# A change to a kernel

A Trainium2 kernel in raw Bass. Each change is traced through the code before it is run; then its result is given, and at the end why.

## The inputs

From the reference program:

~~~python
D_MODEL = 1024
BATCH = 1
SEQ = 512
DEPTH = 2
DEC_BATCH = 1
DEC_SEQ = 32
PAST_LEN = 256
CHUNK = 64
QBLK = 128
RBLK = 16
N_AB = (DEPTH + 1) // 2
N_CD = DEPTH // 2
A_HEADS = 4
A_DK = 128
A_DV = 128
B_HEADS = 4
B_DK = 64
B_DV = 128
B_GATE_RANK = 16
B_GATE_NORM = 16.0
C_HEADS = 8
C_HD = 64
D_HEADS = 8
D_KV_HEADS = 2
D_HD = 64
IDX_HEADS = 4
IDX_DIM = 64
IDX_TOPK_MAX = 256
IDX_SCALE = (IDX_DIM ** -0.5) * (IDX_HEADS ** -0.5)
FFN_HIDDEN = ((8 * D_MODEL // 3 + 255) // 256) * 256
AB_SIZES = (A_HEADS * A_DK, A_HEADS * A_DK, A_HEADS * A_DV, A_HEADS * A_DV,
            B_HEADS * B_DK, B_HEADS * B_DK, B_HEADS * B_DV, B_HEADS * B_DV, B_GATE_RANK)
AB_IN = sum(AB_SIZES)
AB_MIX = A_HEADS * A_DV + B_HEADS * B_DV
CD_SIZES = (C_HEADS * C_HD, C_HEADS * C_HD, C_HEADS * C_HD, C_HEADS,
            D_HEADS * D_HD, D_KV_HEADS * D_HD, D_KV_HEADS * D_HD, IDX_HEADS * IDX_DIM, IDX_DIM, IDX_HEADS)
CD_IN = sum(CD_SIZES)
F32 = jnp.float32
def setup_inputs(seed: int = 0) -> dict:
    key = jax.random.key(seed)
    ks = iter(jax.random.split(key, 32))
    def nrm(shape, scale=1.0, offset=0.0):
        return offset + scale * jax.random.normal(next(ks), shape, dtype=F32)
    return {
        'x_prompt': nrm((BATCH, SEQ, D_MODEL)),
        'x_sample': nrm((DEC_BATCH, DEC_SEQ, D_MODEL)),
        'state_hgrn': nrm((N_AB, DEC_BATCH, A_HEADS, A_DK, A_DV), 0.5),
        'state_gla': nrm((N_AB, DEC_BATCH, B_HEADS, B_DK, B_DV), 1.0),
        'cache_fox_k': nrm((N_CD, DEC_BATCH, PAST_LEN, C_HEADS, C_HD)),
        'cache_fox_v': nrm((N_CD, DEC_BATCH, PAST_LEN, C_HEADS, C_HD)),
        'cache_fox_logf': jax.nn.log_sigmoid(nrm((N_CD, DEC_BATCH, PAST_LEN, C_HEADS), 0.5, 2.0)),
        'cache_dsa_k': nrm((N_CD, DEC_BATCH, PAST_LEN, D_KV_HEADS, D_HD)),
        'cache_dsa_v': nrm((N_CD, DEC_BATCH, PAST_LEN, D_KV_HEADS, D_HD)),
        'cache_dsa_ik': nrm((N_CD, DEC_BATCH, PAST_LEN, IDX_DIM)),
        'norm_mix': nrm((DEPTH, D_MODEL), 0.05, 1.0),
        'norm_ffn': nrm((DEPTH, D_MODEL), 0.05, 1.0),
        'norm_final': nrm((D_MODEL,), 0.05, 1.0),
        'ab_w_in': nrm((N_AB, D_MODEL, AB_IN), D_MODEL ** -0.5),
        'ab_w_out': nrm((N_AB, AB_MIX, D_MODEL), AB_MIX ** -0.5),
        'hgrn_lb_logits': nrm((N_AB + 1, A_HEADS * A_DK), 0.5),
        'hgrn_gnorm': nrm((N_AB, A_DV), 0.05, 1.0),
        'gla_w_gk': nrm((N_AB, B_GATE_RANK, B_HEADS * B_DK), B_GATE_RANK ** -0.5),
        'gla_b_gk': nrm((N_AB, B_HEADS * B_DK), 0.1),
        'gla_gnorm': nrm((N_AB, B_DV), 0.05, 1.0),
        'cd_w_in': nrm((N_CD, D_MODEL, CD_IN), D_MODEL ** -0.5),
        'cd_w_out': nrm((N_CD, CD_MIX, D_MODEL), CD_MIX ** -0.5),
        'fox_f_bias': nrm((N_CD, C_HEADS), 0.1, 2.0),
        'ffn_w_in': nrm((DEPTH, D_MODEL, 2 * FFN_HIDDEN), D_MODEL ** -0.5),
        'ffn_w_out': nrm((DEPTH, FFN_HIDDEN, D_MODEL), FFN_HIDDEN ** -0.5),
    }
def setup_inputs(seed=0):
    import zlib
    import numpy as np
    out = dict(_drawn_inputs(seed))
    spreads = {}
    factors = {}
    for name, (base, spread) in spreads.items():
        noise = np.random.default_rng([zlib.crc32(name.encode()), seed]).standard_normal(out[name].shape)
        drawn = base * np.exp(spread * noise) if base else spread * noise
        out[name] = __import__('jax').numpy.asarray(drawn.astype(out[name].dtype))
    for name, factor in factors.items():
        out[name] = (out[name] * factor).astype(out[name].dtype)
    return out
~~~

## The kernel

This version passes the check below. Parts that the changes do not touch are left out, as marked.

~~~python
from contextlib import ExitStack
import concourse.bass as bass
from concourse import mybir
ALU = mybir.AluOpType
ACT = mybir.ActivationFunctionType
F32 = mybir.dt.float32
F32R = mybir.dt.float32r
BF16 = mybir.dt.bfloat16
U32 = mybir.dt.uint32
AX_X = mybir.AxisListType.X
P = 128
SLOTS = 4
# ... lines 13 to 15 left out
        self.eng, self.sem, self.n = eng, sem, 0
# ... lines 17 to 23 left out
def build(nc, I, O):
    D = I["x_prompt"].shape[2]
    TP = I["x_prompt"].shape[1]
    TS = I["x_sample"].shape[1]
    T = TP + TS
    KT = D // P
    NT = TP // P
    HALF = T // 2
    AH, ADK, ADV = I["state_hgrn"].shape[2:]
    BH, BDK, BDV = I["state_gla"].shape[2:]
    PAST, CH, HD = I["cache_fox_k"].shape[2:]
# ... lines 35 to 40 left out
    BLK = 32
    MID = BLK // 2 - 1
    NB = TP // BLK
# ... lines 44 to 70 left out
    OFG = DKV * HD + 4 * IDX + IDX + 4
    TBW = OFG + CH
# ... lines 73 to 78 left out
            plan.append(cols(w, k, 2, c0, n))
    units = [("b", t) for t in range(BH // 2)] + [("a", u) for u in range(AH)]
    NU = len(units)
# ... lines 82 to 88 stand in the diff
        order.append(len(plan))
        plan.append(cols(w_ab, 0, KT, c0, P))
    def plan_key(u):
        if u < NU:
            kind, i = units[u]
            if kind == "b":
                order.append(("gk", u))
# ... lines 96 to 102 left out
    C_BV = len(plan)
# ... lines 104 to 110 left out
        for e, c0 in enumerate([AG + i * P] if kind == "a" else [BG + 2 * i * P, BG + (2 * i + 1) * P]):
# ... lines 112 to 126 left out
    C_M1 = len(plan)
# ... lines 128 to 130 left out
    C_CK = [len(plan) + t for t in range(4)]
    for t in range(4):
        plan.append(cols(w_cd, 0, KT, CK + t * P, P))
    C_CQ = []
    for t in range(4):
        if t == 2:
            C_CV = len(plan)
# ... lines 138 to 147 left out
    for m in range(KT):
        ch = [(whole, (KT, P), slice(0, 4), w_cdo[0:4 * P, m * P:(m + 1) * P].rearrange("(k p) n -> p k n", p=P))]
        for g in range(2):
            r0 = 4 * P + g * 4 * HD
            ch.append((slice(g * HD, g * HD + HD), (KT, P), slice(4, 8),
                       w_cdo[r0:r0 + 4 * HD, m * P:(m + 1) * P].rearrange("(k p) n -> p k n", p=HD)))
# ... lines 154 to 158 left out
    use = [0] * SLOTS
    for c, ch in enumerate(plan):
# ... lines 161 to 167 stand in the diff
            jof[c] = jof[c0]
    with ExitStack() as ctx:
        def sb(name, shape, dt=F32):
            return ctx.enter_context(nc.sbuf_tensor(name, shape, dt))
        sems = {}
        def sem(name):
            if name not in sems:
                sems[name] = ctx.enter_context(nc.semaphore(name))
            return sems[name]
        xT = sb("xT", [P, KT, T])
        xh, xl = sb("x_hi", [P, KT, T], F32R), sb("x_lo", [P, KT, T], F32R)
# ... lines 179 to 189 stand in the diff
        used = [0]
        def area(n):
# ... lines 192 to 194 left out
        raw_landed = [sem(f"raw_landed{s}") for s in range(SLOTS)]
        hi_done, lo_done, chunk_done = sem("hi_done"), sem("lo_done"), sem("chunk_done")
        job_done = sem("job_done")
        pair_free = [sem("pair_free0"), sem("pair_free1")]
        dve_s, act_s, pe_s, pool_s = sem("dve_s"), sem("act_s"), sem("pe_s"), sem("pool_s")
        s_par, s_const = sem("s_par"), sem("s_const")
# ... lines 201 to 206 stand in the diff
        o_hi, o_lo = sem("o_hi"), sem("o_lo")
        x_turned, y_turned, y_ready = sem("x_turned"), sem("y_turned"), sem("y_ready")
        s_out = sem("s_out")
        rows, prow = [], {}
        for names, src, n in [(("mix0", "mix1"), I["norm_mix"], 8), (("ffn0", "ffn1"), I["norm_ffn"], 8), (("final",), I["norm_final"], 8),
                              (("lb0", "lb1"), I["hgrn_lb_logits"], 4), (("ga",), I["hgrn_gnorm"], 1), (("gb",), I["gla_gnorm"], 1),
                              (("bgk",), I["gla_b_gk"], 2)]:
            at = sum(r[1] for r in rows)
            for j, name in enumerate(names):
                prow[name] = at + j * n
            src = src.rearrange("l (k p) -> (l k) p", p=P) if len(src.shape) == 2 else src.rearrange("(k p) -> k p", p=P)
            rows.append((src, n * len(names)))
        NPR = sum(r[1] for r in rows)
        def pc(name, k=0):
# ... lines 221 to 226 stand in the diff
        par_in = arena[0:NPR, 6000:6000 + P]
        NR = 4
# ... lines 229 to 231 left out
        rstd = sb("rstd", [P, T])[:, :]
        rcol = small[:, 44:44 + NT + 1]
# ... lines 234 to 245 left out
        def wait_freed(eng, c, it=0):
            eng.wait_ge(frees(c), jof[c] // 2 + 1 + 2 * it)
# ... lines 248 to 260 left out
        rst = area((NB + 1) * ADV).rearrange("p (n v) -> p n v", n=NB + 1)
# ... lines 262 to 264 left out
        m0_only = sb("m0_only", [P, BH * BDK + P + T // 2])[:, :]
        wgk = m0_only[0:RANK, 0:BH * BDK]
        matt = m0_only[:, BH * BDK:BH * BDK + P]
        smask = m0_only[:, BH * BDK + P:BH * BDK + P + T // 2].bitcast(BF16)
        cm = small[:, 1:25]
# ... lines 270 to 276 stand in the diff
        r_kt, r_ktm, r_att, r_attm, r_w, r_r, r_intra, r_o, r_ors, r_tm, r_ot, m0_out = (sem(n) for n in (
            "keys_turned", "keys_copied", "att_done", "att_masked", "update_done", "state_done", "intra_done", "o_done",
            "o_rstd", "o_normed", "o_turned", "m0_out"))
        rss = [small[:, 101 + 5 * e:106 + 5 * e] for e in range(2)]
# ... lines 281 to 327 left out
        SW = TBW - DKV * HD
        stage = x_area[:, PAST + 3 * T:PAST + 3 * T + (NT + 1) * SW].rearrange("p (i n) -> p i n", i=NT + 1)
        at = PAST + 3 * T + (NT + 1) * SW
# ... lines 331 to 337 left out
        s_m1in, s_m1c, c_turned, c_out, m1_out = (sem(n) for n in ("m1_in", "m1_const", "cache_turned", "cache_taken", "m1_out"))
        tb_out, i_turned, i_out, lf_biased, lf_abs, lf_ready, lf_turned, lf_out, cp_done = (sem(n) for n in (
            "tb_taken", "idx_turned", "idx_taken", "lf_biased", "lf_abs", "lf_ready", "lf_turned", "lf_taken", "cp_done"))
        sc_done, sc_relu, sc_acc, cv_out, k_turned, k_taken = (sem(n) for n in (
            "score_done", "score_relu", "score_added", "cv_taken", "k_turned", "k_taken"))
        at_m, at_l, at_mx, at_e, at_r, at_p, at_t, at_v, at_h, at_o = (sem(n) for n in (
            "att_masks", "att_logits", "att_max", "att_exp", "att_rec", "att_probs", "att_turned", "att_values",
# ... lines 345 to 350 stand in the diff
        NX = len(groups)
        NS = NX // 2
# ... lines 353 to 355 left out
        def _(sp):
            def load(c, it=0, at=None):
                if c >= SLOTS or not isinstance(it, int):
                    sp.wait_ge(lo_done, c - SLOTS + 1 + 4 * it)
                for parts, shape, sub, src in plan[c]:
                    v = raw[parts, c % SLOTS, 0:shape[0] * shape[1]].rearrange("p (k n) -> p k n", k=shape[0])
                    v = v[:, sub, :] if isinstance(sub, slice) else v[:, sub[0], sub[1]]
                    sp.dma_start(v, src if at is None else at).then_inc(raw_landed[c % SLOTS], 16)
# ... lines 364 to 374 left out
            for i in range(NT):
                sp.dma_start(x_in[:, i, :], I["x_prompt"][0, i * P:(i + 1) * P, :]).then_inc(x_landed[i], 16)
# ... lines 377 to 404 left out
        def _(pool):
# ... lines 406 to 456 left out
            for c in range(C_M1, C_O1 + LEAD):
                lo(c)
                if c - LEAD in C_CK + C_CQ:
# ... lines 460 to 462 left out
                    pool.tensor_tensor(tile, tile, rstd[:, :], ALU.mult).then_inc(k_scaled, 1)
# ... lines 464 to 468 left out
        def _(act):
            ch = Chain(act, act_s)
            def hi(c, it=0):
# ... lines 472 to 477 left out
                act.activation(wh[:, s, :], raw[:, s, :], ACT.Copy).then_inc(hi_done, 1)
            def first_x():
# ... lines 480 to 483 left out
                for k in (0, 2):
                    act.wait_ge(x_turned, k + 1)
                    act.activation(xT[:, k, 0:TP], ps[:, 4 + k, :], ACT.Copy).then_inc(xc_act, 1)
                act.wait_ge(s_part, 2)
                for k in range(KT):
                    if k in (0, 2):
                        act.wait_ge(xc_act, k // 2 + 1)
                    act.wait_ge(xc_dve, X_COPIED[k])
# ... lines 492 to 503 stand in the diff
            def rms(n, b=6):
                act.wait_ge(s_ss, n + 1)
                act.wait_ge(s_const, 3)
                if n < 4:
                    ch.link(act.activation(two(rstd), ps[:, b:b + 2, 0:HALF], ACT.Ln, bias=eps_c, scale=1.0 / D))
                    act.activation(rstd, rstd, ACT.Exp, scale=-0.5).then_inc(s_rs, 1)
                if n in (0, 2, 4):
                    key = "norm" if n else "norm0"
                    for m, i0, i1 in token_tiles:
                        ins = act.activation(rcol[0:m, i0:i1], ps[0:m, b, HALF + i0:HALF + i1], ACT.Ln if n < 4 else ACT.Sqrt,
                                             bias=eps_c[0:m], scale=1.0 / D)
                    ins.then_inc(frees(key) if n < 4 else s_rt, 1)
                    if n == 4:
                        return
                    wait_freed(act, key)
                    for m, i0, i1 in token_tiles:
                        ins = act.activation(rcol[0:m, i0:i1], rcol[0:m, i0:i1], ACT.Exp, scale=-0.5)
                    ins.then_inc(s_rt, 1)
                    act.wait_ge(s_rt, n // 2 + 1)
            def next_x(n, c0, m):
                wait_freed(act, c0 + m)
                if n < 4:
                    act.activation(xh[:, m, :], xT[:, m, :], ACT.Copy, scale=pc(norm_names[n], m)).then_inc(s_nh, 1)
                if m >= 3:
                    act.wait_ge(s_acc, (KT - 1) * n + m - 2)
                act.activation(acc if m == 0 else sq2[:, m % 2, :], xT[:, m, :], ACT.Square).then_inc(s_sq, 1)
            def ffn_part(l, cb, itp, hx, n, last=False):
                with act.Fori(0, n // 2) as i:
                    it = itp + i
                    for k in range(4):
# ... lines 534 to 537 left out
                        else:
                            wait_freed(act, cb + k, it)
                            act.activation(oh[:, bass.ds(i * 2 + k // 2, 1), :], fh[:, k // 2:k // 2 + 1, :],
                                           ACT.Copy).then_inc(f_hi, 1)
# ... lines 542 to 560 left out
            def key_gates(u):
# ... lines 562 to 565 left out
                if kind == "a":
# ... lines 567 to 569 left out
                    act.activation(t2, t2, ACT.Ln).then_inc(u_act, 1)
                else:
                    act.wait_ge(gk_done, i + 1)
                    ch.link(act.activation(two(t1), pair(("gk", u)), ACT.Abs, bias=pc("bgk", i)))
                    ch.link(act.activation(t1, t1, ACT.Exp, scale=-1.0))
                    act.activation(t1, t1, ACT.Ln, bias=ones[:, 0:1]).then_inc(u_act, 1)
            def decays(u):
                kind, a0, d0 = units[u][0], UA[u], UD[u]
# ... lines 578 to 584 stand in the diff
            def query_gate(u):
                ahead(c_query[u])
                if units[u][0] == "a":
                    wait_done(act, c_query[u])
                    act.activation(two(t4), pair(c_query[u]), ACT.Sigmoid).then_inc(u_act, 1)
# ... lines 590 to 596 left out
            def turned_keys(u):
# ... lines 598 to 603 left out
                act.activation(ktm[0:TS, NT, :], ps[0:TS, 5, 2 * P:3 * P], ACT.Copy).then_inc(r_ktm, 1)
            def states(u):
                kind, i, hs, s0 = unit(u)
                act.wait_ge(state_final, 2 * (u + 1))
                for ko, kz, vc, hd in hs:
                    for out, n in (("p_", NB - 1), ("s_", NB)):
                        dst = O[out + "hgrn"][0, 0, hd] if kind == "a" else O[out + "gla"][0, 0, hd - AH]
                        act.dma_start(dst, rst[ko:ko + kz, n, :]).then_inc(m0_out, 16)
            def head_out(u, e):
# ... lines 613 to 621 left out
                for m, i0, i1 in token_tiles:
                    r = rss[e][0:m, i0:i1]
                    ins = act.activation(r, r, ACT.Sqrt, bias=eps_c[0:m], scale=1.0 / ADV)
                ins.then_inc(r_ors, 1)
            def head_hi(u, e):
# ... lines 627 to 644 stand in the diff
            act.activation(two(lrT), ps[0:RANK, jl:jl + 2, 0:HALF], ACT.Copy).then_inc(frees(C_LR), 1)
            key_gates(0)
            query_gate(0)
            decays(0)
            take_values(C_BV, AH * ADV)
# ... lines 650 to 672 left out
            def take(c, dst, scale=1.0):
                ahead(c)
                wait_done(act, c)
                act.activation(dst.rearrange("p (h t) -> p h t", h=2), pair(c), ACT.Copy, scale=scale).then_inc(frees(c), 1)
# ... lines 677 to 697 left out
            def attention(dsa):
# ... lines 699 to 707 left out
                def copy_turned(s):
# ... lines 709 to 714 left out
                    if tiles is None:
                        act.activation(pt[0][:, 0:2 * P], b[:, 0:2 * P], ACT.Copy)
                        act.activation(pt[0][0:TS, 2 * P:3 * P], b[0:TS, 2 * P:3 * P], ACT.Copy).then_inc(at_c[0], 1)
                    else:
                        n = tiles[-1][1] + tiles[-1][2]
                        act.activation(pt[0][:, 0:n], b[:, 0:n], ACT.Copy).then_inc(at_c[0], 1)
                def outputs(x):
# ... lines 722 to 724 left out
                    if pi < 4:
                        act.activation(oh[:, 4 * dsa + pi, 0:TP], b, ACT.Copy).then_inc(at_h, 1)
# ... lines 727 to 731 left out
                for s in range(NS + 1):
                    if s < NS:
                        copy_turned(s)
                    if 2 * s - 1 in pairs_end:
                        outputs(2 * s - 1)
# ... lines 737 to 749 stand in the diff
            act.wait_ge(lf_biased, 2)
            for n, (m, i0, i1) in enumerate(token_tiles):
                a_ = lf_a[0:m, i0:i1]
                ch.link(act.activation(a_, lf_z[0:m, i0:i1], ACT.Abs))
                ch.link(act.activation(a_, a_, ACT.Exp, scale=-1.0))
# ... lines 755 to 760 left out
            for r, parts in enumerate([[(0, 0, P, iqT[:, 0]), (1, 0, P, iqT[:, 1])], [(0, 0, IDX, ikT), (1, IDX, P, ikT)]]):
                act.wait_ge(i_turned, r + 1)
                if r == 1:
                    act.wait_ge(lf_turned, 1)
                    for n0, b, o, m in ((0, 4, 2 * P, 2 * P), (2 * P, 6, 2 * P, 2 * P), (TP + PAST, 5, 2 * P + TS, TS)):
                        act.activation(lf[:, n0:n0 + m], ps[0:CH, b, o:o + m], ACT.Copy).then_inc(lf_out, 1)
                for n, p0, p1, dst in parts:
                    for b, n0, n1 in split:
                        act.activation(dst[p0:p1, n0:n1], ps[p0:p1, 4 + 2 * n + b, 0:n1 - n0], ACT.Copy).then_inc(i_out, 1)
# ... lines 770 to 774 left out
            take(C_CQ[0], qT[:, 0], 1.0 / 8.0)
            relus(2)
            take(C_CQ[1], qT[:, 1], 1.0 / 8.0)
            relus(3)
            for c in range(C_CV, C_CV + 4):
# ... lines 780 to 787 stand in the diff
            out_tm("fox_v", cv)
            take(C_CQ[2], qT[:, 2], 1.0 / 8.0)
            take(C_CQ[3], qT[:, 3], 1.0 / 8.0)
            act.wait_ge(m1_out, 16 * 8)
            take_keys(k_out, CH * HD, 0)
# ... lines 793 to 810 left out
        def _(pe):
# ... lines 812 to 815 left out
            def job(c, xs, it=0, n=KT, M=P, ready=None, ks=None, begin=True, end=True):
                if begin:
                    pe.wait_ge(lo_done, c + 1 + 4 * it)
                    wait_pair(jof[c], 2 * it)
                s, b = c % SLOTS, 2 * (jof[c] % 2)
                ks = ks or list(range(n))
                for k in ks:
                    if ready is not None:
                        ready(k)
                    for a, (w, x) in enumerate(PASSES):
                        for h in range(2):
                            mm = pe.matmul(ps[0:M, b + h, 0:HALF], w[:, s, k * M:(k + 1) * M],
                                           xs[x][:, k, h * HALF:(h + 1) * HALF],
                                           start=(begin and k == ks[0] and a == 0), stop=(end and k == ks[-1] and a == 2))
                if end:
                    mm.then_inc(chunk_done, 1)
            pe.wait_ge(s_const, 3)
            for _ in range(36):
                pe.matmul(ps[:, 3, 0:P], ident[:, :], ident[:, :], start=True, stop=True)
# ... lines 835 to 841 stand in the diff
            pe.transpose(ps[:, 3, 2 * P:2 * P + NPR], par_in[0:NPR, :], ident[0:NPR, 0:NPR]).then_inc(s_part, 1)
            pe.wait_ge(x_landed[NT], 16)
            pe.wait_ge(s_part, 2)
            for k in range(KT):
                mm = pe.transpose(ps[:, 3, k * TS:(k + 1) * TS], xs_in[:, k * P:(k + 1) * P], ident[0:TS, 0:TS])
            mm.then_inc(x_turned, 1)
            def turn_last_x():
                pe.wait_ge(xc_dve, 3)
# ... lines 850 to 852 left out
            def first_section():
                bank_free = [(xc_act, 1), (xc_dve, 1), (xc_act, 2), (xc_dve, 2), (xc_dve, 4)]
                for q in range(KT // 2):
                    pe.wait_ge(hi_done, q + 1)
                    for kk in range(2):
                        k = 2 * q + kk
                        pe.wait_ge(raw_lo, k + 1)
                        for a, (w, x) in enumerate(PASSES):
                            if a == 2 and kk == 0:
                                pe.wait_ge(lo_done, q + 1)
                            for i in range(NT + 1):
                                if k == 0 and a == 0:
                                    pe.wait_ge(*bank_free[i])
                                out = ps[:, 4 + i, :] if i < NT else ps[0:TS, 2 * (jof[0] % 2), :]
                                mm = pe.matmul(out, (oh, ol)[x][:, k, i * P:min(T, (i + 1) * P)], w[:, q, kk * 512:(kk + 1) * 512],
                                               start=(k == 0 and a == 0), stop=(k == KT - 1 and a == 2))
                        if k == 0:
# ... lines 870 to 876 stand in the diff
                if n < 4:
                    for h in range(2):
                        mm = pe.matmul(ps[:, b + h, 0:HALF], ones[:, :], acc[:, h * HALF:(h + 1) * HALF], start=True, stop=True)
                if n in (0, 2, 4):
                    for i in range(NT + 1):
                        m = P if i < NT else TS
                        mm = pe.matmul(ps[0:m, b, HALF + i:HALF + i + 1], acc[:, i * P:i * P + m], ones[:, 0:1],
                                       start=True, stop=True)
                mm.then_inc(s_ss, 1)
            def xready(n):
                return lambda k: pe.wait_ge(s_nl, KT * n + k + 1)
            def turn_caches():
                pe.wait_ge(s_const, 2)
# ... lines 890 to 900 left out
            def ffn_part(l, cb, itp, hx, n, first=False, last=False):
# ... lines 902 to 912 left out
                with pe.Fori(0, 2) as i:
                    for k in range(4):
                        job(cb + 2 * n + k, (oh, ol), itp + i, n=n, ready=lambda k: pe.wait_ge(f_lo, FT * l + hx + k + 1))
            def ffn(l):
                for part in range(2):
                    ffn_part(l, C_F[l], part * 6, part * PART, PART, part == 0)
                ffn_part(l, C_F[l] + 48, 0, 2 * PART, FT - 2 * PART, last=True)
# ... lines 920 to 925 stand in the diff
                    pe.wait_ge(lo_done, c0 + q + 1)
                    s = (c0 + q) % SLOTS
                    for kk in range(2):
# ... lines 929 to 939 stand in the diff
            def key_jobs(u):
                kind, i, hs, s0 = unit(u)
                if kind == "b":
                    j = jof["gk", u]
                    wait_pair(j)
                    wait_freed(pe, C_LR)
# ... lines 946 to 950 left out
            def at(b, n0, n1):
# ... lines 952 to 960 left out
            def turn_and_score(u):
                pe.wait_ge(u_dve, UD[u + 1])
                if u > 0:
                    pe.wait_ge(r_r, (NB + 1) * u)
                else:
                    pe.wait_ge(s_val, NT + 2)
                for t in range(NT + 1):
                    n = P if t < NT else TS
                    b, o = (4, t * P) if t < 2 else (5, (t - 2) * P)
# ... lines 970 to 975 stand in the diff
                    wait_pair(jof["score", u])
                    scores(u, 1, 2 * (jof["score", u] % 2))
# ... lines 978 to 983 left out
            def updates(u):
                wait_freed(pe, C_BV)
# ... lines 986 to 991 left out
            def outputs(u):
                kind, i, hs, s0 = unit(u)
                base = (NB + 1) * u
                pe.wait_ge(r_r, base + NB - 3)
                update(u, NB, ps[:, 4, 0:P]).then_inc(r_w, 1)
                pe.wait_ge(r_r, base + NB)
                for e, (ko, kz, vc, hd) in enumerate(hs):
                    ob = obank(e)
                    if e:
                        wait_freed(pe, ("score", u))
                        pe.wait_ge(r_r, base + NB + 1)
# ... lines 1003 to 1080 left out
            def attention(dsa):
# ... lines 1082 to 1092 left out
                def masks(x):
# ... lines 1094 to 1097 left out
                    if tiles is None:
                        for k, t, e, _, _, _, o in heads_of(x):
                            if dsa:
                                mm = pe.matmul(L[o:o + 32, 0:KS], identb[0:TS, 0:TS], mb[4][0:TS, :], start=True, stop=False,
                                               skip_group_check=True, tile_position=(0, o))
                            else:
                                pe.matmul(L[o:o + 32, 0:KS], sel[0:96, k, 0:TS], cp[0:96, TP:W], start=True, stop=False,
                                          skip_group_check=True, tile_position=(0, o))
                                mm = pe.matmul(L[o:o + 32, PAST:KS], identb[0:TS, 0:TS], caus[0:TS, 0:TS], start=False, stop=False,
                                               skip_group_check=True, tile_position=(0, o))
# ... lines 1108 to 1115 left out
                def logits(s):
# ... lines 1117 to 1119 left out
                    if tiles is None:
                        for x in pair_x:
                            L = ps[:, x % 6, :]
                            for k, t, e, ks_, kc_, _, o in heads_of(x):
# ... lines 1124 to 1126 left out
                                mm = pe.matmul(L[o:o + 32, PAST:KS], q[:, TP:T], ks_[:, TP:T], start=False, stop=True,
                                               skip_group_check=True, tile_position=(e * HD, o))
# ... lines 1129 to 1189 left out
            def turn_keys(src, base):
                for i in range(NT + 1):
# ... lines 1192 to 1194 left out
                    for t in range(len(src)):
                        mm = pe.transpose(ps[0:n, 4 + i % 4, t * P:(t + 1) * P], src[t][:, i * P:i * P + n], ident[:, :])
                    mm.then_inc(k_turned, 1)
            X1 = (xh, xl)
            pe.wait_ge(c_out, 5)
            def mixer_norm():
# ... lines 1201 to 1208 stand in the diff
            turn_idx([(4 * IDX, IDX), (3 * IDX, P)])
            pe.wait_ge(lf_ready, 2)
            for i in range(NT + 1):
                n = P if i < NT else TS
                b, o = (4 + i // 2 * 2, (2 + i % 2) * P) if i < NT else (5, 2 * P + TS)
                mm = pe.transpose(ps[0:CH, b, o:o + n], lft[0:n, i, :], ident[0:n, 0:n])
            mm.then_inc(lf_turned, 1)
            job(C_CK[2], X1)
            scores(0)
            job(C_CK[3], X1)
            scores(1)
            job(C_CQ[0], X1)
            scores(2)
            job(C_CQ[1], X1)
# ... lines 1223 to 1229 stand in the diff
            turn_keys([kT[:, t, :] for t in range(4)], 0)
            wait_freed(pe, C_CQ[3])
            wait_freed(pe, C_CQ[2])
# ... lines 1233 to 1266 left out
        def _(dve):
            ch = Chain(dve, dve_s)
            def add_square(n, m):
                dve.wait_ge(s_sq, KT * n + m + 1)
                if m > 1:
                    dve.wait_ge(s_acc, (KT - 1) * n + m - 1)
# ... lines 1273 to 1279 stand in the diff
                                         op0=ALU.mult, op1=ALU.subtract).then_inc(raw_lo, 1)
            first_copy(1)
            first_copy(3)
            dve.wait_ge(s_part, 1)
            dve.tensor_copy(par[:, 0:NPR], ps[:, 3, 2 * P:2 * P + NPR]).then_inc(s_part, 1)
            dve.wait_ge(x_turned, KT)
            dve.tensor_copy(xT[:, :, TP:T], ps[:, 3, 0:KT * TS].rearrange("p (k t) -> p k t", k=KT)).then_inc(xc_dve, 1)
# ... lines 1287 to 1298 left out
            def first_norm():
                def lo_part(k):
                    dve.wait_ge(s_nh, k + 1)
                    dve.tensor_tensor(xl[:, k, :], ntmp[:, k % NR, :], xh[:, k, :].bitcast(F32), ALU.subtract).then_inc(s_nl, 1)
                dve.wait_ge(s_rs, 1)
                for k in range(KT):
                    if k >= NR:
                        dve.wait_ge(s_nl, k - NR + 1)
                    dve.scalar_tensor_tensor(out=ntmp[:, k % NR, :], in0=xT[:, k, :], scalar=pc("mix0", k), in1=rstd[:, :],
                                             op0=ALU.mult, op1=ALU.mult).then_inc(s_nt, 1)
# ... lines 1309 to 1311 left out
            def add_back(n, c0):
                def rest(m):
                    if n < 4:
                        dve.wait_ge(s_nh, KT * n + m + 1)
                        dve.scalar_tensor_tensor(out=xl[:, m, :], in0=xT[:, m, :], scalar=pc(norm_names[n], m),
                                                 in1=xh[:, m, :].bitcast(F32), op0=ALU.mult, op1=ALU.subtract).then_inc(s_nl, 1)
# ... lines 1318 to 1414 left out
            def queries(u):
                r, cq = u % 2, c_query[u]
                wait_done(dve, cq)
                if units[u][0] == "a":
# ... lines 1419 to 1421 left out
                    dve.tensor_tensor(qp[:, r, :], qp[:, r, :], t3, ALU.mult).then_inc(q_decayed, 1)
                    dve.wait_ge(q_decayed, units[u][1] + 1)
                else:
                    dve.scalar_tensor_tensor(out=two(qp[:, r, :]), in0=pair(cq), scalar=BDK ** -0.5, in1=two(t3),
                                             op0=ALU.mult, op1=ALU.mult).then_inc(frees(cq), 1)
# ... lines 1427 to 1429 left out
            def out_gate(u, e):
                c = c_gates[u][e]
                dve.wait_ge(gate_sig, heads_before[u] + e + 1)
                dve.tensor_tensor(two(gate[:, e, :]), two(gate[:, e, :]), pair(c), ALU.mult).then_inc(frees(c), 1)
# ... lines 1434 to 1444 left out
            def states(u):
                for n in range(NB):
                    dve.wait_ge(r_w, NW * u + min(n + 1, 4))
                    w = ps[:, 4 + n % 4, n // 4 * P:(n // 4 + 1) * P]
                    if n == 0:
                        dve.tensor_copy(rst[:, 0, :], w).then_inc(r_r, 1)
                    else:
                        dve.wait_ge(r_r, (NB + 1) * u + n)
                        dve.scalar_tensor_tensor(out=rst[:, n, :], in0=rst[:, n - 1, :], scalar=ex[u % 2][:, n:n + 1], in1=w,
                                                 op0=ALU.mult, op1=ALU.add).then_inc(r_r, 1)
            def final_states(u):
                dve.wait_ge(r_w, NW * u + 5)
                dve.scalar_tensor_tensor(out=rst[:, NB, :], in0=unit(u)[3], scalar=ex[u % 2][:, NB:NB + 1], in1=ps[:, 4, 0:P],
# ... lines 1458 to 1464 stand in the diff
                dve.wait_ge(r_w, NW * (u + 1))
                for m, i0, i1 in token_tiles:
# ... lines 1467 to 1473 left out
                dve.tensor_tensor(ktm[:, 0:NT, :], by_value(ps[:, ob, :]), r, ALU.mult).then_inc(r_tm, 1)
                dve.tensor_scalar(ktm[0:TS, NT, :], ps[0:TS, ob + 1, 0:P], rss[e][0:TS, NT:NT + 1], None, ALU.mult).then_inc(r_tm, 1)
# ... lines 1476 to 1487 left out
            def head_lo(u, e):
# ... lines 1489 to 1492 left out
                dve.tensor_tensor(ol[:, hd, :], osb, oh[:, hd, :].bitcast(F32), ALU.subtract).then_inc(o_lo, 1)
# ... lines 1494 to 1703 left out
def kernel(**inputs):
# ... lines 1705 to 1709 left out
    for name in _INS:
        a = np.ascontiguousarray(inputs[name])
        arrays[f"in_{name}"] = a
        I[name] = nc.dram_tensor(f"in_{name}", a.shape, mybir.dt.from_np(a.dtype), kind="ExternalInput").ap()
# ... lines 1714 to 1725 left out
~~~

## The check

Each version is built for the chip and then run in the instruction-level simulator with its race detector on. The run must end, and the outputs must be finite and agree with the reference within bounds. A version can fail by a data race, a semaphore race, a deadlock, NaN or inf, wrong values, a read of memory that it has not written, or a refusal by the build. The simulator fills memory that was never written with NaN and refuses most reads of bytes that still belong to an earlier tile.

## Change 1, to the kernel above

~~~diff
--- before.py
+++ after.py
@@ -82,7 +82,7 @@
     section(w_ab, AI, AH * ADV)
     C_LR = len(plan)
     plan.append(cols(w_ab, 0, KT, BLR, RANK))
-    order = [0, "norm0", C_LR]
+    order = ["norm0", 0, C_LR]
     c_key, c_query, c_gates = [], [], [[] for _ in units]
     def unit_chunk(chunks, c0):
         chunks.append(len(plan))
@@ -161,7 +161,7 @@
         use[c % SLOTS] += 16 * len(ch)
         landed.append(use[c % SLOTS])
     order += [c for c in range(C_O0, C_END) if not (C_M1 < c < C_M1 + 4 or C_CV < c < C_CV + 4)]
-    order.insert(order.index(C_M1) + 1, "norm")
+    order.insert(order.index(C_M1), "norm")
     jof = {key: j for j, key in enumerate(order)}
     for c0 in (0, C_BV, C_M1, C_CV):
         for c in range(c0 + 1, c0 + 4):
@@ -179,11 +179,14 @@
         oh, ol = sb("o_hi", [P, KT, T], F32R), sb("o_lo", [P, KT, T], F32R)
         raw = sb("w_raw", [P, SLOTS, EW])
         wh, wl = sb("w_hi", [P, SLOTS, EW], F32R), sb("w_lo", [P, SLOTS, EW], F32R)
+        rest_sb = oh[0:TS, 0, 0:512]
+        rows2 = ol[:, KT - 1, 0:KT * 2 * TS].rearrange("p (k t) -> p k t", k=KT)
+        ident_r = sb("ident_r", [TS, TS], F32R)
         ident = sb("ident", [P, P])
         identb = sb("identb", [P, P], BF16)
         ones = sb("ones", [P, P])
-        par = sb("par", [P, 64])
-        small = sb("small", [P, 128])
+        par = sb("par", [P, 52])
+        small = sb("small", [P, 112])
         AR = 17408
         arena = sb("arena", [P, AR])
         ps = ctx.enter_context(nc.psum_tensor("ps", [P, 8, 512], F32))
@@ -201,6 +204,7 @@
         x_landed = [sem(f"x_landed{i}") for i in range(NT + 1)]
         xc_act, xc_dve, raw_hi, raw_lo = sem("x_copied_act"), sem("x_copied_dve"), sem("raw_x_hi"), sem("raw_x_lo")
         s_part = sem("s_part")
+        rest_copied, rest_added, rows_paired = sem("rest_copied"), sem("rest_added"), sem("rows_paired")
         s_sq, s_ss, s_rs, s_nt, s_nh, s_nl = (sem(n) for n in ("sq_done", "ss_done", "rstd_done", "norm_done", "norm_hi", "norm_lo"))
         f_sig, f_mul, f_hi, f_lo = sem("f_sig"), sem("f_mul"), sem("f_hi"), sem("f_lo")
         s_acc, s_rt, x_scaled, k_scaled = sem("squares_added"), sem("rcol_done"), sem("x_scaled"), sem("k_scaled")
@@ -221,6 +225,7 @@
             return par[:, prow[name] + k:prow[name] + k + 1]
         eps_c = small[:, 0:1]
         X_COPIED = (3, 3, 3, 3, 4, 5, 6, 7)
+        X_BANK = (4, 5, 6, 7, 2, 0, 1, 3)
         norm_names = ["mix0", "ffn0", "mix1", "ffn1", "final"]
         x_in = arena[:, 0:NT * D].rearrange("p (i d) -> p i d", i=NT)
         xs_in = arena[0:TS, NT * D:(NT + 1) * D]
@@ -270,7 +275,7 @@
         lb, oml = small[:, 25:29], small[:, 29:33]
         tail_, ee = small[:, 33:33 + NB + 1], small[:, 50:50 + NB + 1]
         ex = [small[:, 67 + 17 * r:84 + 17 * r] for r in range(2)]
-        tx = sb("tx", [P, 2, NB + 1])
+        tx = sb("tx", [P, 2, 2])
         s_m0in, s_m0c, gk_done, u_act, u_dve = (sem(n) for n in ("m0_in", "m0_const", "gk_done", "unit_act", "unit_dve"))
         s_val, s_lb, gate_sig, q_decayed, state_final, att_parts = (sem(n) for n in (
             "val_done", "lb_done", "gate_sig", "q_decayed", "state_final", "att_parts"))
@@ -345,6 +350,7 @@
             "att_hi", "att_lo"))
         at_c = [sem("att_copied0"), sem("att_copied1")]
         N_M0_OUT = sum(2 * (1 if kind == "a" else 2) for kind, _ in units)
+        SECTIONS = [C_BV, C_M1, C_CV]
         groups = [(2 * t + e, tiles) for t in range(4)
                   for tiles in ([(0, 0, P), (1, P, 2 * P)], [(2, 0, 3 * P)], [(3, 0, 4 * P)]) for e in range(2)]
         groups += [(w, None) for w in range(2)]
@@ -492,12 +498,16 @@
                     act.activation(oh[:, k, :], xT[:, k, :], ACT.Copy, scale=pc("mix0", k)).then_inc(raw_hi, 1)
                     if k % 2 == 0:
                         hi(k // 2)
+            def pair_rows(n):
+                act.wait_ge(s_nl, KT * (n + 1))
+                for x, at in ((xh, 0), (xl, TS)):
+                    act.activation(rows2[:, :, at:at + TS], x[:, :, TP:T], ACT.Copy).then_inc(rows_paired, 1)
             def first_norm():
                 for k in range(KT):
                     if k >= 3:
                         act.wait_ge(s_acc, k - 2)
                     act.activation(acc if k == 0 else sq2[:, k % 2, :], xT[:, k, :], ACT.Square).then_inc(s_sq, 1)
-                rms(0, 2)
+                rms(0, 0)
                 for k in range(KT):
                     act.wait_ge(s_nt, k + 1)
                     act.activation(xh[:, k, :], ntmp[:, k % NR, :], ACT.Copy).then_inc(s_nh, 1)
@@ -578,7 +588,7 @@
                 scale = 1.0 if kind == "a" else 1.0 / 16.0
                 act.wait_ge(u_dve, d0 + PRE[kind] + 5)
                 act.activation(ex[u % 2], ee, ACT.Exp, scale=scale).then_inc(u_act, 1)
-                act.activation(tx[:, u % 2, :], tail_, ACT.Exp, scale=scale).then_inc(u_act, 1)
+                act.activation(tx[:, u % 2, :], tail_[:, NB - 1:NB + 1], ACT.Exp, scale=scale).then_inc(u_act, 1)
                 act.activation(t3, t2, ACT.Exp, scale=scale).then_inc(u_act, 1)
                 act.wait_ge(u_act, a0 + (5 if kind == "a" else 4))
                 act.activation(t2, t2, ACT.Exp, scale=-scale).then_inc(u_act, 1)
@@ -627,18 +637,29 @@
                 h = heads_before[u] + e
                 wait_freed(act, ("turn", u, e))
                 act.activation(oh[:, unit(u)[2][e][3], :], osb, ACT.Copy).then_inc(o_hi, 1)
+            def copy_rest(c0, N):
+                act.activation(rest_sb[:, 0:N], ps[TS:2 * TS, 2 * (jof[c0] % 2), 0:N], ACT.Copy).then_inc(rest_copied, 1)
+            def wait_rest(c0):
+                act.wait_ge(rest_added, SECTIONS.index(c0) + 1)
             def take_values(c0, v0, rows=None):
                 for c in range(c0, c0 + 4):
                     ahead(c)
                 wait_done(act, c0 + 3)
                 for i in range(NT):
+                    if i == 2 and c0 in SECTIONS:
+                        copy_rest(c0, 512)
                     act.activation(val[:, i, v0:v0 + 512], ps[:, 4 + i, :], ACT.Copy, scale=rows[:, i:i + 1] if rows is not None else 1.0)\
                        .then_inc(s_val, 1)
+                if c0 in SECTIONS:
+                    wait_rest(c0)
                 act.activation(val[0:TS, NT, v0:v0 + 512], ps[0:TS, 2 * (jof[c0] % 2), :], ACT.Copy,
                                scale=rows[0:TS, NT:NT + 1] if rows is not None else 1.0).then_inc(frees(c0), 1)
             act.wait_ge(s_lb, 2)
             act.activation(cm[:, 4:12], cm[:, 4:12], ACT.Exp).then_inc(s_lb, 1)
+            act.wait_ge(s_const, 3)
+            act.activation(ident_r[:, :], ident[0:TS, 0:TS], ACT.Copy).then_inc(rest_copied, 1)
             take_values(0, 0, rcol)
+            pair_rows(0)
             ahead(C_LR)
             wait_done(act, C_LR)
             jl = 2 * (jof[C_LR] % 2)
@@ -737,13 +758,17 @@
                     if s + 2 < NS:
                         exps(2 * s + 4)
                         exps(2 * s + 5)
+            pair_rows(2)
             hp[0] = C_M1 + LEAD
             for c in range(C_M1, C_M1 + 4):
                 ahead(c)
             rms(2, 2 * (jof["norm"] % 2))
             wait_done(act, C_M1 + 3)
-            for i in [NT] + list(range(NT)):
+            copy_rest(C_M1, TBW)
+            for i in range(NT + 1):
                 m, b = (P, 4 + i) if i < NT else (TS, 2 * (jof[C_M1] % 2))
+                if i == NT:
+                    wait_rest(C_M1)
                 act.activation(dv[0:m, i, :], ps[0:m, b, 0:P], ACT.Copy, scale=rcol[0:m, i:i + 1])
                 act.activation(stage[0:m, i, :], ps[0:m, b, P:TBW], ACT.Copy, scale=rcol[0:m, i:i + 1]).then_inc(tb_out if i < NT else frees(C_M1), 1)
             ahead(C_CK[0])
@@ -780,8 +805,11 @@
                 ahead(c)
             wait_done(act, C_CV + 3)
             act.wait_ge(sc_acc, 16)
+            copy_rest(C_CV, CH * HD)
             for i in range(NT + 1):
                 m, b = (P, 4 + i) if i < NT else (TS, 2 * (jof[C_CV] % 2))
+                if i == NT:
+                    wait_rest(C_CV)
                 act.activation(cv[0:m, i, :], ps[0:m, b, :], ACT.Copy, scale=rcol[0:m, i:i + 1]).then_inc(cv_out if i < NT else frees(C_CV), 1)
             act.wait_ge(cv_out, NT)
             act.wait_ge(frees(C_CV), jof[C_CV] // 2 + 1)
@@ -835,7 +863,7 @@
             for i in range(NT):
                 pe.wait_ge(x_landed[i], 16)
                 for k in range(KT - 1):
-                    mm = pe.transpose(ps[:, (4 + k) % 8, i * P:(i + 1) * P], x_in[:, i, k * P:(k + 1) * P], ident[:, :])
+                    mm = pe.transpose(ps[:, X_BANK[k], i * P:(i + 1) * P], x_in[:, i, k * P:(k + 1) * P], ident[:, :])
                     if i == NT - 1:
                         mm.then_inc(x_turned, 1)
             pe.wait_ge(s_par, 16 * len(rows))
@@ -870,7 +898,7 @@
                             turn_last_x()
                         if k == 4:
                             pe.wait_ge(xc_dve, 7)
-                            norm(0, 2)
+                            norm(0, 0)
                     mm.then_inc(chunk_done, 1)
             def norm(n, b=6):
                 pe.wait_ge(s_acc, (KT - 1) * (n + 1))
@@ -920,6 +948,19 @@
             def out_projection(c0, ready, m0=0):
                 for m in range(m0, KT):
                     job(c0 + m, (oh, ol), ready=ready)
+            def add_rest(c0, N):
+                def run(k):
+                    if k == 4:
+                        n = SECTIONS.index(c0) + 1
+                        pe.wait_ge(rest_copied, n + 1)
+                        pe.matmul(ps[0:TS, 2 * (jof[c0] % 2), 0:N], ident_r[:, :], rest_sb[:, 0:N], start=False, stop=True,
+                                  skip_group_check=True).then_inc(rest_added, 1)
+                return run
+            def both_ready(f, g):
+                def run(k):
+                    f(k)
+                    g(k)
+                return run
             def tm_section(c0, N, ready=None, between=None):
                 wait_pair(jof[c0])
                 for q in range(KT // 2):
@@ -929,11 +970,16 @@
                         k = 2 * q + kk
                         if ready is not None:
                             ready(k)
-                        for i in range(NT + 1):
-                            out = ps[:, 4 + i, 0:N] if i < NT else ps[0:TS, 2 * (jof[c0] % 2), 0:N]
+                        for i in range(NT):
                             for a, (w, x) in enumerate(PASSES):
-                                mm = pe.matmul(out, (xh, xl)[x][:, k, i * P:min(T, (i + 1) * P)], w[:, s, kk * N:(kk + 1) * N],
-                                               start=(k == 0 and a == 0), stop=(k == KT - 1 and a == 2))
+                                pe.matmul(ps[:, 4 + i, 0:N], (xh, xl)[x][:, k, i * P:(i + 1) * P], w[:, s, kk * N:(kk + 1) * N],
+                                          start=(k == 0 and a == 0), stop=(k == KT - 1 and a == 2))
+                    if q == 0:
+                        pe.wait_ge(rows_paired, 4 if c0 >= C_M1 else 2)
+                    for kk in range(2):
+                        for w in (wh, wl):
+                            mm = pe.matmul(ps[0:2 * TS, 2 * (jof[c0] % 2), 0:N], rows2[:, 2 * q + kk, :], w[:, s, kk * N:(kk + 1) * N],
+                                           start=(q + kk == 0 and w is wh), stop=(2 * q + kk == KT - 1 and w is wl))
                     mm.then_inc(chunk_done, 1)
                     if q == 0 and between is not None:
                         between()
@@ -970,6 +1016,7 @@
                     mm = pe.transpose(ps[0:n, b, o:o + P], kp[:, u % 2, t * P:t * P + n], ident[:, :])
                 mm.then_inc(r_kt, 1)
                 if u == 0:
+                    add_rest(C_BV, BH * BDV)(4)
                     pe.wait_ge(s_val, 2 * NT)
                 scores(u, 0, 6)
                 if last(u):
@@ -1201,8 +1248,9 @@
                 wait_pair(jof["norm"])
                 norm(2, 2 * (jof["norm"] % 2))
             tm_section(C_M1, TBW, ready=xready(2), between=mixer_norm)
-            job(C_CK[0], X1)
+            job(C_CK[0], X1, ready=add_rest(C_M1, TBW))
             pe.wait_ge(tb_out, NT)
+            wait_freed(pe, C_M1)
             turn_idx([(0, P), (P, P)])
             job(C_CK[1], X1)
             pe.wait_ge(i_out, 4)
@@ -1223,7 +1271,7 @@
             scores(3)
             pe.wait_ge(sc_relu, 16)
             tm_section(C_CV, CH * HD)
-            job(C_CQ[2], X1)
+            job(C_CQ[2], X1, ready=add_rest(C_CV, CH * HD))
             job(C_CQ[3], X1)
             pe.wait_ge(cv_out, NT)
             pe.wait_ge(k_scaled, 4)
@@ -1273,7 +1321,7 @@
                 dve.tensor_tensor(acc, acc, sq2[:, m % 2, :], ALU.add).then_inc(s_acc, 1)
             def first_copy(k):
                 dve.wait_ge(x_turned, k + 1 if k < KT - 1 else KT + 1)
-                dve.tensor_copy(xT[:, k, 0:TP], ps[:, (4 + k) % 8, :]).then_inc(xc_dve, 1)
+                dve.tensor_copy(xT[:, k, 0:TP], ps[:, X_BANK[k], :]).then_inc(xc_dve, 1)
             def first_lo(k):
                 dve.wait_ge(raw_hi, k + 1)
                 dve.scalar_tensor_tensor(out=ol[:, k, :], in0=xT[:, k, :], scalar=pc("mix0", k), in1=oh[:, k, :].bitcast(F32),
@@ -1458,7 +1506,7 @@
                                          op0=ALU.mult, op1=ALU.add).then_inc(r_r, 1)
                 dve.wait_ge(r_r, (NB + 1) * (u + 1))
                 for n in (NB - 1, NB):
-                    dve.tensor_scalar(rst[:, n, :], rst[:, n, :], tx[:, u % 2, n:n + 1], None, ALU.mult).then_inc(state_final, 1)
+                    dve.tensor_scalar(rst[:, n, :], rst[:, n, :], tx[:, u % 2, n - NB + 1:n - NB + 2], None, ALU.mult).then_inc(state_final, 1)
             def head_norm(u, e):
                 h, ob = heads_before[u] + e, obank(e)
                 dve.wait_ge(r_ors, h + 1)
~~~

### Trace

1. The hunks, in order.
- `order` starts `["norm0", 0, C_LR]`, and `"norm"` goes in front of C_M1. This changes two pairs of `jof` values, so PSUM banks and `pair_free` indices.
- SBUF: `rest_sb` (oh partitions 0..31, k=0), `rows2` (ol k=7) and `ident_r` are new. `par` shrinks to 52, `small` to 112, `tx` to [P,2,2].
- Semaphores `rest_copied`, `rest_added`, `rows_paired`; tables `X_BANK`, `SECTIONS`.
- ACT: `pair_rows`, `rms(0, 0)`, sliced `tx`, `copy_rest`, `wait_rest`, and the copy order at C_M1.
- PE: transposes through `X_BANK`, `norm(0, 0)`, `add_rest`, unused `both_ready`, a 64-row group in `tm_section`, an added `wait_freed(pe, C_M1)`.
- DVE: `first_copy` through `X_BANK`, a new `tx` index.

2. Opening banks. Now `jof["norm0"]`=0, `jof[0]`=1 and `jof[C_LR]`=2. The sample part of section 0 uses bank 2, the norm uses banks 0 and 1. Transposes k=0..6 use 4,5,6,7,2,0,1. `bank_free[4]` is `(xc_dve, 4)`. The DVE increments are k=1, k=3, sample rows, k=4, so 4 means that k=4, now in bank 2, is copied. `norm(0, 0)` waits for `xc_dve` 7, which covers k=5 and k=6 in banks 0 and 1. `X_BANK[7]`=3 equals the old (4+7)%8. This closes.

3. Could C_LR overwrite the norm? It is job 2 on pair 0, whose predecessor is norm0. `rms` gives `frees("norm0")` on the rcol instruction, which follows the rstd read on strict-FIFO ACT. Job 3 uses pair 1 and needs section 0 freed; `take_values(0, 0, rcol)` does that before `key_gates(0)`. From C_LR on this first swap leaves the indices as before.

4. Sizes. Parameter rows: 16+16+8+8+1+1+2 = 52, equal to `par`. The highest printed `small` column is `rss[1]` = 106:111, inside 112. `tail_[:, NB-1:NB+1]` is columns 15 and 16, and `n - NB + 1` gives 0 and 1 for n=15, 16. `rows2` has 8*64 = 512 columns, under T=544. SBUF per partition: +128 for `ident_r`, -48, -64, -120; the total falls.

5. Is `rows2` free when written? `pair_rows(0)` follows `take_values(0, ...)`, which waited for the last chunk of section 0, so the matmul reads of ol k=7 are complete. It waits `s_nl` 8, so xh and xl are complete. `pair_rows(2)` waits `s_nl` 24; those values need xT after the last FFN projection, which comes after the PE read ol. Heads 6 and 7 belong to the second "b" unit, after the C_BV section in PE order. Each call increments `rows_paired` twice: 2 before C_BV, 4 before C_M1 and C_CV, matching the waits.

6. The new group. `rows2[:, k, :]` is 128 x 64, the output is partitions 0..63. Rows 0..31 collect xh·wh + xh·wl, rows 32..63 collect xl·wh + xl·wl. `start` is true only at k=0 with wh. In the Trainium skill's "PSUM" page, a first_mm clears the bank's bits on the quadrants it writes, here both. The sum contains the three former products plus the small xl·wl, so values hold.

7. `add_rest` multiplies `ident_r` (exact 0/1) by `rest_sb` with start=False onto partitions 0..31. Bits there are set by the section's group. Could another start clear them? For C_M1 the norm uses the other pair, as does CK[0]: with norm j, C_M1 is j+1 and CK[0] j+2. CK[1], j+3, must wait for C_M1 freed. For C_CV, CQ[2] is on the other pair and CQ[3] waits. For C_BV the transposes go to banks 4 and 5. The bits survive. Rounding the small term to F32R costs nothing noticeable.

8. Copy counts. `rest_copied`: ident 1, C_BV 2, C_M1 3, C_CV 4; `add_rest` waits n+1 = 2, 3, 4. `rest_added` reaches 1, 2, 3, matching `wait_rest`. All increments of each come from one engine. `rest_sb` is rewritten only after the previous `wait_rest`; `head_hi` on the same ACT queue also comes later. Operand starts 32 and 0 are quadrant starts; the output is SBUF.

9. Is there a cycle at C_BV? ACT waits for `rest_added` 1. PE reaches `add_rest` after `u_dve` UD[1] and `s_val` NT+2 = 6. The first NT come from section 0 and two more from i=0,1, before `copy_rest` at i == 2. `decays(0)` precedes `take_values(C_BV, ...)` on ACT. So no printed wait closes a loop. Any jobs between the section and `turn_and_score(0)` are left out; two of them would need C_BV freed, and this stays unseen.

10. Cycle at C_M1? ACT runs `ahead` for four chunks and `rms(2, ...)`, frees the norm, then does `copy_rest`. PE is in CK[0], which needs norm freed and its own chunk split. `ahead(C_M1 + 3)` appears to reach past that chunk, though its body is left out. At k=4 PE adds the rest. At C_CV, CQ[2] stands the same way, its pair freed by `take(C_CQ[1], ...)` earlier on ACT. Both close on what is printed.

11. Changed order at C_M1. Before, `[NT] + list(range(NT))` made `tb_out` >= NT imply `stage[NT]` was written. Now NT is last and signals only `frees(C_M1)`. PE's `turn_idx` gets `wait_freed(pe, C_M1)`. Who else reads `stage[0:TS, NT]`? The forget-gate bias behind `lf_biased` probably does, and its waits are left out and unaltered. If it waits only for `tb_out`, that is a race; the printed lines do not decide it.

12. C_CV ordering: NT was already last there and the ACT waits for `frees(C_CV)` explicitly. `turn_keys` follows CQ[3], which waited for that pair. Closed.

13. Weighing. Banks, counts, sizes and the accumulation arithmetic all close. The riskiest new access is the start=False add into the sample rows, closed by `rest_copied` n+1 and by the freed-pair rule that keeps the bank untouched. The open risks are an unseen reader of `stage[NT]` (a data race) and possible unseen jobs after C_BV (a deadlock). The forecast is a pass, with that reservation.

Verdict before the run: it passes the check (chance of passing: 66 in 100).

### Result

The version passed the check. It also gave the right result on a Trainium2 chip.

## Why change 1 passed

A near version deadlocked:

~~~text
DeadlockException: Deadlock detected!
simulate(): machine quiescent with 54 timeline(s) still parked — deadlock:
  core 0 I-11639: parked on SemWait { wait: SyncWait { sync_type: semaphore, id: 108, ant_name: Some("pair_free0"), wait_mode: sem_ge_imm, wait_value: Some(57), wait_reg: None }, receive_overhead_ns: 11 }
  core 0 I-1782: parked on SemWait { wait: SyncWait { sync_type: semaphore, id: 127, ant_name: Some("rest_added"), wait_mode: sem_ge_imm, wait_value: Some(2), wait_reg: None }, receive_overhead_ns: 8 }
[cut]
~~~

From that version to this one:

~~~diff
--- before.py
+++ after.py
@@ -83,5 +83,5 @@
     C_LR = len(plan)
     plan.append(cols(w_ab, 0, KT, BLR, RANK))
-    order = [0, "norm0", C_LR]
+    order = ["norm0", 0, C_LR]
     c_key, c_query, c_gates = [], [], [[] for _ in units]
     def unit_chunk(chunks, c0):
@@ -162,5 +162,5 @@
         landed.append(use[c % SLOTS])
     order += [c for c in range(C_O0, C_END) if not (C_M1 < c < C_M1 + 4 or C_CV < c < C_CV + 4)]
-    order.insert(order.index(C_M1) + 1, "norm")
+    order.insert(order.index(C_M1), "norm")
     jof = {key: j for j, key in enumerate(order)}
     for c0 in (0, C_BV, C_M1, C_CV):
@@ -226,4 +226,5 @@
         eps_c = small[:, 0:1]
         X_COPIED = (3, 3, 3, 3, 4, 5, 6, 7)
+        X_BANK = (4, 5, 6, 7, 2, 0, 1, 3)
         norm_names = ["mix0", "ffn0", "mix1", "ffn1", "final"]
         x_in = arena[:, 0:NT * D].rearrange("p (i d) -> p i d", i=NT)
@@ -507,5 +508,5 @@
                         act.wait_ge(s_acc, k - 2)
                     act.activation(acc if k == 0 else sq2[:, k % 2, :], xT[:, k, :], ACT.Square).then_inc(s_sq, 1)
-                rms(0, 2)
+                rms(0, 0)
                 for k in range(KT):
                     act.wait_ge(s_nt, k + 1)
@@ -863,5 +864,5 @@
                 pe.wait_ge(x_landed[i], 16)
                 for k in range(KT - 1):
-                    mm = pe.transpose(ps[:, (4 + k) % 8, i * P:(i + 1) * P], x_in[:, i, k * P:(k + 1) * P], ident[:, :])
+                    mm = pe.transpose(ps[:, X_BANK[k], i * P:(i + 1) * P], x_in[:, i, k * P:(k + 1) * P], ident[:, :])
                     if i == NT - 1:
                         mm.then_inc(x_turned, 1)
@@ -898,5 +899,5 @@
                         if k == 4:
                             pe.wait_ge(xc_dve, 7)
-                            norm(0, 2)
+                            norm(0, 0)
                     mm.then_inc(chunk_done, 1)
             def norm(n, b=6):
@@ -1321,5 +1322,5 @@
             def first_copy(k):
                 dve.wait_ge(x_turned, k + 1 if k < KT - 1 else KT + 1)
-                dve.tensor_copy(xT[:, k, 0:TP], ps[:, (4 + k) % 8, :]).then_inc(xc_dve, 1)
+                dve.tensor_copy(xT[:, k, 0:TP], ps[:, X_BANK[k], :]).then_inc(xc_dve, 1)
             def first_lo(k):
                 dve.wait_ge(raw_hi, k + 1)
~~~

The weak point is the new handshake after the C_M1 section. PE adds the remainder inside `job(C_CK[0], X1, ready=add_rest(C_M1, TBW))`, at k = 4. ACT frees C_M1 only after `wait_rest(C_M1)`. `job` first runs `wait_pair(jof[c], 2 * it)`, and pairs alternate with `jof`. With `order.insert(order.index(C_M1), "norm")` the sequence is norm j, C_M1 j+1, C_CK[0] j+2. C_CK[0] therefore reuses the pair of the norm, which ACT frees in `rms(2, ...)` before `copy_rest` and `wait_rest`. The first job that needs the pair of C_M1 is C_CK[1], after the add.

In the near version `"norm"` stood at `order.index(C_M1) + 1`, giving C_M1 j, norm j+1, C_CK[0] j+2. C_CK[0] then waited for C_M1 to be freed, while ACT waited for the add inside C_CK[0]. The message fits: I-1782 parked on `rest_added` 2, the value for C_M1 in `SECTIONS`, and I-11639 on `pair_free0` 57, the value at which C_M1 is freed. The deciding rule comes from the code: a job may not wait for a pair whose release depends on a matmul inside that job. The `"norm0"` swap with its bank changes does not bear on this cycle.

The trace in hindsight. The forecast was right. Step 10 decided it: ACT frees the norm before `copy_rest`, and C_CK[0] needs only that pair; step 7 supplies the numbering j, j+1, j+2. Step 10 rested on the left-out body of `ahead`, step 9 on left-out lines after C_BV, and step 11 guessed at the reader of `stage[0:TS, NT]`. The pass settles the deadlock doubts of steps 9 and 10, and shows that the simulator found no race for step 11.

To carry over. When a step that frees a PSUM pair is made to wait for a matmul issued inside a later job, compute that job's pair from the job order and check that its own entry wait is not for the same pair.
